# A change to a kernel

A Trainium2 kernel in raw Bass. Each change is traced through the code before it is run; then its result is given, and at the end why.

## The inputs

From the reference program:

~~~python
D_MODEL = 1024
BATCH = 1
SEQ = 512
DEPTH = 1
HEAD_DIM = 64
SWA_Q_HEADS = 8
SWA_KV_HEADS = 2
SWA_GROUP = SWA_Q_HEADS // SWA_KV_HEADS
WINDOW = 128
DIFF_HEADS = 4
DIFF_V_DIM = 2 * HEAD_DIM
SWA_WIDTH = SWA_Q_HEADS * HEAD_DIM
DIFF_WIDTH = DIFF_HEADS * DIFF_V_DIM
MIX_WIDTH = SWA_WIDTH + DIFF_WIDTH
QA_COLS = SWA_Q_HEADS * HEAD_DIM
KA_COLS = SWA_KV_HEADS * HEAD_DIM
VA_COLS = SWA_KV_HEADS * HEAD_DIM
QB_COLS = DIFF_HEADS * 2 * HEAD_DIM
KB_COLS = DIFF_HEADS * 2 * HEAD_DIM
VB_COLS = DIFF_HEADS * DIFF_V_DIM
IN_COLS = QA_COLS + KA_COLS + VA_COLS + QB_COLS + KB_COLS + VB_COLS
IN_SPLITS = (QA_COLS, QA_COLS + KA_COLS, QA_COLS + KA_COLS + VA_COLS,
             QA_COLS + KA_COLS + VA_COLS + QB_COLS,
             QA_COLS + KA_COLS + VA_COLS + QB_COLS + KB_COLS)
Q_BLOCK = 128
D_FF = 4 * D_MODEL
CONV_WIDTH = 3
EPS = 1e-6
N_HEADS = 16
ATTN_WIDTH = N_HEADS * HEAD_DIM
KV_LATENT = 128
IDX_HEADS = 8
IDX_DIM = 64
TOPK_MAX = 256
RNN_WIDTH = 1024
def setup_inputs(seed=0):
    out = dict(first_inputs(seed))
    for name, value in second_inputs(seed + 1).items():
        if name != "x":
            out[name + "_2"] = value
    return out
def setup_inputs(seed=0):
    import zlib
    import numpy as np
    out = dict(_drawn_inputs(seed))
    spreads = {}
    factors = {'diff_lq1': 8.0,
     'conv_b': 2.714,
     'norm_gain_2': 6.655,
     'b_merge_2': 37.799,
     'kv_norm_gain_2': 8.0,
     'idx_ln_gain_2': 8.0,
     'idx_ln_bias_2': 8.0,
     'conv_b_2': 24.26,
     'b_rg_a_2': 64.0,
     'b_rg_x_2': 64.0,
     'final_norm_gain_2': 31.111}
    for name, (base, spread) in spreads.items():
        noise = np.random.default_rng([zlib.crc32(name.encode()), seed]).standard_normal(out[name].shape)
        drawn = base * np.exp(spread * noise) if base else spread * noise
        out[name] = __import__('jax').numpy.asarray(drawn.astype(out[name].dtype))
    for name, factor in factors.items():
        out[name] = (out[name] * factor).astype(out[name].dtype)
    return out
~~~

## The kernel

This version passes the check below. Parts that the changes do not touch are left out, as marked.

~~~python
from contextlib import ExitStack
import concourse.bass as bass
from concourse import mybir
F32 = mybir.dt.float32
F32R = mybir.dt.float32r
I32 = mybir.dt.int32
ALU = mybir.AluOpType
ACT = mybir.ActivationFunctionType
AX_X = mybir.AxisListType.X
P = 128
S = 512
D = 1024
DC = D // P
NB = S // P
HD = 64
SWA_PAIRS = 4
DIFF_HEADS = 4
MLA_HEADS = 16
IDX_HEADS = 8
TOPK = 128
EPS = 1e-6
SCALE = HD ** -0.5
FAR = 1e30
LAMBDA_INIT = 0.2
SLOPES_1 = sorted([2.0 ** -(i + 1) for i in range(8)] + [2.0 ** -(0.5 * (2 * i + 1)) for i in range(4)], reverse=True)
SLOPES_2 = [2.0 ** (-8.0 * (i + 1) / MLA_HEADS) for i in range(MLA_HEADS)]
STAGES = [("in1", 3), ("fill1", 6), ("out1", 4), ("up0", 8), ("up1", 8), ("dn0", 4), ("up2", 8), ("dn1", 4),
          ("up3", 8), ("dn2", 4), ("dn3", 4), ("in2a", 7), ("xr", 4), ("rg", 8), ("wr", 4),
          ("ga", 4), ("mga", 4), ("ap", 4), ("out2", 4)]
FIRST, NPANELS = {}, 0
# ... lines 31 to 33 left out
LO_STAGES = ("up0", "up1", "dn0", "up2", "dn1", "up3", "dn2", "dn3", "rg")
LO_ON_DVE = [True] * 3 + [False] * (NPANELS - 3)
LO_ON_DVE[FIRST["in2a"][0]] = LO_ON_DVE[FIRST["in2a"][0] + 1] = True
for _name in LO_STAGES:
    for _p in range(FIRST[_name][0], FIRST[_name][0] + FIRST[_name][1]):
        LO_ON_DVE[_p] = True
FILL_TILES = [(6, 10), (14, 15), (7, 11), (16, 17), (8, 12), (9, 13)]
PAIR_HEADS = [(j, SWA_PAIRS + j) for j in range(SWA_PAIRS)]
COLS, NCOLS = {}, 0
for _name, _n in [("attn_pre", 8), ("swa_out", 4), ("subln", 1), ("attn_post", 8), ("ffn_pre", 8),
                  ("cw0", 64), ("cw1", 64), ("cw2", 64), ("cb", 64), ("ffn_post", 8), ("norm2", 8),
                  ("b_merge", 16), ("kv_norm", 1), ("ln_g", 1), ("ln_b", 1), ("rw", 32), ("rb", 8),
                  ("b_rg_a", 8), ("b_rg_x", 8), ("lru", 8), ("final", 8), ("sinks", 8)]:
    COLS[_name] = NCOLS
    NCOLS += _n
class Count:
    def __init__(self, sem):
        self.sem, self.n = sem, 0
    def __call__(self, ins):
        ins.then_inc(self.sem, 1)
        self.n = self.n + 1
def build(nc, panels, xT, cols_in, lamv_in, rgw_in, uk_in, uv_in, fin_in, out):
    spill = nc.dram_tensor("x2_spill", (P, DC, S), F32, kind="Internal").ap()
    with ExitStack() as ctx:
        KB = 1024
        ARENA0 = 16512 + 32
        def at(name, shape, kb, dt=F32):
            size = 4
            for n in shape[1:]:
                size *= n
            assert kb * KB + size <= 207.5 * KB, (name, kb, size)
            return nc.alloc_sbuf_tensor_at(name, shape, dt, offset=ARENA0 + int(kb * KB))
        def sem(name):
            return ctx.enter_context(nc.semaphore(name))
        XT = at("XT", [P, DC, S], 0)
        XH = at("XH", [P, DC, S], 16, F32R)
        XL = at("XL", [P, DC, S], 32, F32R)
        WH = at("WH", [P, 2, DC, 256], 48, F32R)
        WL = at("WL", [P, 2, DC, 256], 64, F32R)
        RAW = at("RAW", [P, 2, DC * 256], 80)
        PROJ = at("PROJ", [P, 18, S], 96)
        VA = at("VA", [P, NB, P], 132)
        VB = at("VB", [P, DIFF_HEADS, NB, P], 134)
        MIX = at("MIX", [P, DC, S], 142)
        SQ1 = at("SQ1", [P, DC, S], 142)
        NDS = at("NDS", [P, 256], 158)
        NECF = at("NECF", [P, S], 159)
        PD = [at(f"PD{k}", [P, 2, S], 162 + 4 * k) for k in range(3)]
        PTD = at("PTD", [P, 2, NB, S], 174)
        PTW = at("PTW", [P, 2, 2, NB * 256], 174)
        MR = at("MR", [P, S], 194)
        MSQ = at("MSQ", [P, DC, S], 96)
        Y1 = at("Y1", [P, DC, S], 142)
        Y4 = at("Y4", [P, NB, 2 * S], 162)
        SQY = at("SQY", [P, DC, S], 96)
        AH = at("AH", [P, 2, DC, S], 96, F32R)
        AL = at("AL", [P, 2, DC, S], 128, F32R)
        F4 = at("F4", [P, NB, 2 * S], 160)
        U = at("U", [P, 2, 2, S], 176)
        C = at("C", [P, 2, 2, S], 184)
        Z = at("Z", [P, 2, S], 192)
        SQF = at("SQF", [P, DC, S], 96)
        QT = at("QT", [P, 8, S], 96)
        CKV = at("CKV", [P, 2, S], 112)
        XR = at("XR", [P, 8, S], 118)
        GR = at("GR", [P, 8, S], 134)
        RH = at("RH", [P, 8, S], 118, F32R)
        RL = at("RL", [P, 8, S], 134, F32R)
        GA = at("GA", [P, 8, S], 150)
        MGA = [at(f"MGA{k}", [P, 2, S], kb) for k, kb in enumerate((4, 134, 138, 146))]
        OLO = at("OLO", [P, 8, S], 96, F32R)
        QI = at("QI", [P, 4, S], 150)
        QIH = at("QIH", [P, 4, S], 118, F32R)
        QIL = at("QIL", [P, 4, S], 126, F32R)
        KIH = at("KIH", [P, S], 134, F32R)
        KIL = at("KIL", [P, S], 136, F32R)
        CSQ = at("CSQ", [P, 2, S], 158)
        KC = at("KC", [P, S], 162)
        WXT = at("WXT", [P, S], 187)
        MD = at("MD", [P, 1152], 166)
        RLU = at("RLU", [P, 2, S], 191)
        XC = at("XC", [P, 2, 2, S], 171)
        RGT = at("RGT", [P, 4, 2, S], 179)
        M2 = at("M2", [P, 8, S], 171)
        SG = at("SG", [P, 2, S], 191)
        RGW = at("RGW", [P, 8, P], 0)
        UK = at("UK", [P, MLA_HEADS, HD], 8)
        UV = at("UV", [P, MLA_HEADS, HD], 12)
        PM = [at(f"PM{k}", [P, 2, S], kb) for k, kb in enumerate((118, 122, 0))]
        PTM = at("PTM", [P, 2, NB, S], 126)
        KT = at("KT", [P, 2, S], 142)
        SGA = at("SGA", [P, 2, S], 146)
        VV = at("VV", [P, 2, NB, P], 187)
        NEC = at("NEC", [P, P], 204)
        X3T = at("X3T", [P, NB, 2 * S], 150)
        OT = at("OT", [P, NB, 2 * S], 118)
        FG = at("FG", [P, 2 * S], 134)
        COL = at("COL", [P, NCOLS], 196)
        EC = at("EC", [P, S], 198)
        IDN = at("IDN", [P, P], 200)
        O1024 = at("O1024", [P, P], 200.5)
        O512 = at("O512", [P, P], 203)
        O128 = at("O128", [P, P], 203.5)
        R = at("R", [P, S], 201)
        DG = at("DG", [P, NB, P], 180)
        LV = at("LV", [P, 4, HD], 205)
        SM = at("SM", [P, 240], 206)
        PG = ctx.enter_context(nc.psum_tensor("PG", [P, 4, S], F32))
        PX = ctx.enter_context(nc.psum_tensor("PX", [P, 4, S], F32))
        BANKS = {"n2": [PX[:, 1, :], PX[:, 0, :], PX[:, 2, :], PG[:, 1, :], PX[:, 3, :], PG[:, 0, :]],
                 "n4": [PX[:, 0, :], PX[:, 1, :], PX[:, 2, :], PX[:, 3, :], PG[:, 0, :], PG[:, 1, :]]}
        for banks in BANKS.values():
            banks += banks[:2]
        TURN = {"n2": 0, "n4": 1, "n6": 2}
        OUT_ORDER = [(0, 0), (0, 1), (1, 0), (1, 1), (2, 0), (3, 0), (3, 1), (2, 1)]
        def col(name, k, n=1):
            return COL[:, COLS[name] + k:COLS[name] + k + n] if isinstance(k, int) else \
                COL[:, bass.ds(k + COLS[name], n)]
        SMN = [0]
        def small(n):
            SMN[0] += n
            assert SMN[0] <= 240
            return SM[:, SMN[0] - n:SMN[0]]
        LAM = small(1)
        LDOT = small(2)
        NEG_SP4 = small(8)
        POS_SP4 = small(8)
        HALF_B = small(16)
        HALF_M = small(16)
        SP = small(24)
        NSK = small(8)
        QSC = small(SWA_PAIRS)
        SUBLN = small(1)
        EPST = small(1)
        MX3 = small(6)
        ES = small(4)
        M8 = small(24)
        WX = small(32)
        NM3 = small(6)
        DEN3 = small(6)
        RTL = small(1)
        KSC = small(8)
        WORD = small(1)
        SSA = small(NB)
        SSB = small(NB)
        MSV = small(NB)
        MSR = small(NB)
        RTK = small(3 * NB)
        loaded_x = [sem(f"loaded_x{k}") for k in range(4)]
        loaded_lam = sem("loaded_lam")
        loaded_c = sem("loaded_c")
        loaded_b2 = sem("loaded_b2")
        loaded_f = sem("loaded_f")
        spilled = sem("spilled")
        reloaded = sem("reloaded")
        stored = sem("stored")
        raw_in = [sem("raw_in0"), sem("raw_in1")]
        w_hi = sem("w_hi")
        w_lo = sem("w_lo")
        panel_done = sem("panel_done")
        evac = sem("evac")
        consts = sem("consts")
        act_step = sem("act_step")
        dve_step = sem("dve_step")
        named = {}
        def once(name):
            if name not in named:
                named[name] = sem(name)
            return named[name]
        FIRST_TILES = [(0, 4), (0, 5), (0, 6), (1, 4)]
        IDX_PLACES = {3: {5 + 4 * n: n for n in range(3)}, 4: {3 + 4 * n: 3 + n for n in range(3)}}
        block = ctx.enter_context(nc.Block())
        def pairs(eng, name, step, skip=0):
            p0, n = FIRST[name]
            if n - skip >= 4:
                with eng.Fori(0, (n - skip) // 2) as i:
                    for b in range(2):
                        step(i * 2 + (p0 + skip + b), i * 2 + (skip + b), b, i)
            else:
                for k in range(skip, n - (n - skip) % 2):
                    step(p0 + k, k, (k - skip) % 2, None)
            if (n - skip) % 2:
                step(p0 + n - 1, n - 1, 0, None)
        def xT_chunks(k):
            return xT.rearrange("(c p) n -> p c n", p=P)[:, 2 * k:2 * k + 2, :]
        @block.sync
        def _(sp):
            sp.dma_start(RAW[:, 0, :], panels[0]).then_inc(raw_in[0], 16)
            for k in (2, 3):
                sp.dma_start(XT[:, 2 * k:2 * k + 2, :], xT_chunks(k)).then_inc(loaded_x[k], 16)
            sp.dma_start(RAW[:, 1, :], panels[1]).then_inc(raw_in[1], 16)
            sp.dma_start(LV[:], lamv_in).then_inc(loaded_lam, 16)
            with sp.Fori(1, NPANELS // 2) as i:
                for s in range(2):
                    sp.wait_ge(w_lo, i * 2 + (s - 1))
                    sp.dma_start(RAW[:, s, :], panels[bass.ds(i * 2 + s, 1), :, :].rearrange("a p n -> p (a n)"))\
                        .then_inc(raw_in[s], 16)
            for k, (t, f) in enumerate(OUT_ORDER):
                sp.wait_ge(once("out_ready"), k + 1)
                sp.dma_start(out[t * P:(t + 1) * P, f * S:(f + 1) * S], OT[:, t, f * S:(f + 1) * S]).then_inc(stored, 16)
            sp.wait_ge(stored, 128)
        @block.gpsimd
        def _(pool):
            pool.memset(O1024[:], 1.0 / 1024).then_inc(consts, 1)
            pool.memset(IDN[:], 0.0).then_inc(consts, 1)
            pool.wait_ge(consts, 2)
            pool.affine_select(out=IDN[:], in_=IDN[:], compare_op=ALU.not_equal, fill=1.0, base=0,
                               pattern=[[-1, P]], channel_multiplier=1).then_inc(consts, 1)
            dist_i = PD[0][:, 0, :]
            pool.iota(EC[:].bitcast(I32), pattern=[[-1, S]], base=(NB - 1) * P, channel_multiplier=1).then_inc(consts, 1)
            pool.wait_ge(consts, 4)
            pool.tensor_copy(dist_i, EC[:].bitcast(I32)).then_inc(consts, 1)
            pool.wait_ge(consts, 5)
            pool.affine_select(out=EC[:], in_=dist_i, compare_op=ALU.is_ge, fill=FAR,
                               base=(NB - 1) * P, pattern=[[-1, S]], channel_multiplier=1).then_inc(consts, 1)
            pool.wait_ge(consts, 6)
            pool.affine_select(out=PD[1][:, 0, 0:256], in_=EC[:, 2 * P:], compare_op=ALU.is_ge, fill=FAR,
                               base=-1, pattern=[[1, 256]], channel_multiplier=-1).then_inc(consts, 1)
            pool.memset(O512[:], 1.0 / 512).then_inc(consts, 1)
            pool.memset(O128[:], 1.0 / 128).then_inc(consts, 1)
            for p in range(2, NPANELS):
                if LO_ON_DVE[p]:
                    continue
                s = p % 2
                pool.wait_ge(w_hi, p + 1)
                if LO_ON_DVE[p - 1]:
                    pool.wait_ge(w_lo, p)
                for q in range(4):
                    piece = slice(512 * q, 512 * q + 512)
                    ins = pool.tensor_tensor(WL[:, s].rearrange("p a b -> p (a b)")[:, piece], RAW[:, s, piece],
                                             WH[:, s].rearrange("p a b -> p (a b)")[:, piece].bitcast(F32), ALU.subtract)
                ins.then_inc(w_lo, 1)
        @block.tensor
        def _(pe):
            def one_panel(p, s, xh=XH, xl=XL, ready=None, chunk_done=None, quarter_done=None, between={}, inner=None,
                          first=False):
                if not first:
                    pe.wait_ge(w_lo, p + 1)
                if not (isinstance(p, int) and p < 2):
                    pe.wait_ge(evac, p - 1)
                order = [(m, c) for m in range(2) for c in range(DC)]
                if ready is not None:
                    order = [(m, c) for c in range(DC) for m in range(2)]
                for m, c in order:
                    if ready is not None and m == 0:
                        pe.wait_ge(ready[0], ready[1] + c + 1)
                        if first and c == 2:
                            pe.wait_ge(once("first_lo"), 2)
                        if first and c == 4:
                            pe.wait_ge(w_lo, 1)
                    ms = slice(m * P, (m + 1) * P)
                    o = PG[:, 2 * s + m, :]
                    pe.matmul(o, WH[:, s, c, ms], xh[:, c, :], start=(c == 0), stop=False)
                    pe.matmul(o, WH[:, s, c, ms], xl[:, c, :], start=False, stop=False)
                    mm = pe.matmul(o, WL[:, s, c, ms], xh[:, c, :], start=False, stop=(c == DC - 1))
                    if chunk_done is not None and m == 1 and c < 2:
                        chunk_done(c)
                    if quarter_done is not None and (m, c) == (0, 3):
                        quarter_done()
                    if inner is not None and (m, c) == inner[0:2]:
                        inner[2]()
                    if (m, c) == (1, DC - 1):
                        mm.then_inc(panel_done, 1)
                    if m * DC + c in between:
                        idx_scores(between[m * DC + c])
            def panel_piece(p, piece):
                s = p % 2
                if piece == 0:
                    pe.wait_ge(w_lo, p + 1)
                    pe.wait_ge(evac, p - 1)
                passes = [(m, c, w, x) for m in range(2) for c in range(DC) for w, x in ((WH, XH), (WH, XL), (WL, XH))]
                for n in range(6 * piece, 6 * piece + 6):
                    m, c, w, x = passes[n]
                    mm = pe.matmul(PG[:, 2 * s + m, :], w[:, s, c, m * P:(m + 1) * P], x[:, c, :],
                                   start=(n % 24 == 0), stop=(n % 24 == 23))
                if piece == 7:
                    mm.then_inc(panel_done, 1)
            def gemm(name, xh=XH, xl=XL, ready=None, after={}, chunk_done=None, quarter={}):
                p0, _ = FIRST[name]
                peeled = 1 + max([-1, *after, *quarter, 0 if ready else -1, 1 if p0 == 0 else -1])
                for k in range(peeled):
                    one_panel(p0 + k, (p0 + k) % 2, xh, xl, ready if k == 0 else None, chunk_done if k == 0 else None,
                              quarter.get(k))
                    if k in after:
                        after[k]()
                pairs(pe, name, lambda p, k, b, i: one_panel(p, (p0 + peeled + b) % 2, xh, xl), peeled)
            def mean_square(name, parts, bank=1, warm=0):
                for k, (signal, value, tile) in enumerate(parts):
                    if warm and k == 2:
                        keep_warm(8)
                    pe.wait_ge(signal, value)
                    mm = pe.matmul(PX[:, bank, :], O1024[:], tile, start=(k == 0), stop=(k == len(parts) - 1))
                mm.then_inc(once(name + "_sum"), 1)
            def keep_warm(n):
                for _ in range(n):
                    pe.matmul(PX[:, 3, 0:P], O1024[:], O1024[:], start=True, stop=True)
            def gemm_norm(name, norm, src, ready, more={}, chunk_done=None):
                acc = once(norm + "_acc")
                sums = {0: lambda: mean_square(norm, [(acc, 1, src[:, 0, :])])}
                if chunk_done is None:
                    gemm(name, ready=(once(ready), 0), after={**sums, **more})
                else:
                    gemm(name, ready=(once(ready), 0), after=more, chunk_done=chunk_done, quarter={1: sums[0]})
            def down_panel(q, k):
                p = FIRST[f"dn{q}"][0] + k
                f, half = divmod(k, 2)
                pe.wait_ge(w_lo, p + 1)
                if half == 0:
                    pe.wait_ge(evac, p - 2)
                for t in range(NB):
                    o = PG[:, (t + 2) % NB, :] if f else PX[:, t, :]
                    ts = slice(t * P, (t + 1) * P)
                    for c in range(4):
                        wh, wl = (w[:, p % 2].rearrange("p a b -> p (a b)")[:, c * S:(c + 1) * S] for w in (WH, WL))
                        ah, al = (a[:, q % 2, 4 * half + c, ts] for a in (AH, AL))
                        pe.matmul(o, ah, wh, start=(half == 0 and c == 0), stop=False)
                        pe.matmul(o, al, wh, start=False, stop=False)
                        mm = pe.matmul(o, ah, wl, start=False, stop=(half == 1 and c == 3))
                    if half == 1 and t < NB - 1:
                        mm.then_inc(once("dn_tile"), 1)
                mm.then_inc(panel_done, 1)
            def turn_back(norm, y, c, tiles):
                for t in tiles:
                    o = BANKS[norm][c][:, t * P:(t + 1) * P]
                    src = y[:, t, c * P:(c + 1) * P]
                    mm = pe.matmul(o, src, DG[:, t, :], start=True, stop=True)
                if NB - 1 in tiles:
                    mm.then_inc(once("tok_turned"), 1)
            def turn_all(norm, y, last_out):
                pe.wait_ge(once("tok_factor"), 4 * TURN[norm] + 2)
                for c in range(4):
                    turn_back(norm, y, c, (0, 1))
                pe.wait_ge(once("tok_factor"), 4 * TURN[norm] + 3)
                for c in range(4):
                    turn_back(norm, y, c, (2,))
                pe.wait_ge(once("tok_factor"), 4 * TURN[norm] + 4)
                for c in range(4):
                    turn_back(norm, y, c, (3,))
                turn_back(norm, y, 4, range(NB))
                last_out()
                turn_back(norm, y, 5, range(NB))
            def turn_rest(norm, y, new):
                def chunk_done(c):
                    pe.wait_ge(once(new), c + 1)
                    turn_back(norm, y, 6 + c, range(NB))
                return chunk_done
# ... lines 380 to 386 left out
            def turn_values(t, bank):
                tile = 5 if t == 0 else 13 + t
                for b in range(NB):
                    mm = pe.transpose(PX[:, bank, b * P:(b + 1) * P], PROJ[:, tile, b * P:(b + 1) * P], IDN[:])
                mm.then_inc(once("v_turned"), 1)
# ... lines 392 to 432 left out
                    if t == 0:
                        pe.wait_ge(once("mix_split"), c + 1)
                    mm = out_pass(PX[:, 1 + t % 2, :], p, t % 4, c, 0)
                if half == 1:
                    mm.then_inc(panel_done if t % 4 == 3 else once("low_tile"), 1)
            def high_chunk(c, tiles):
                p = FIRST["out1"][0] + 2
                if c == 4:
                    pe.wait_ge(w_lo, p + 1)
                    pe.wait_ge(once("att_logits"), 62 if tiles[0] == 0 else 64)
                pe.wait_ge(once("mix_split"), c + 1)
                for t in tiles:
                    mm = out_pass(PG[:, t, :], p, t, c, 4)
                return mm
            def swa_scores(w):
                j, qb = divmod(w, NB)
                if w >= 2:
                    pe.wait_ge(once("att_logits"), 2 * w - 2)
                for m in range(2):
                    rows = slice(m * HD, (m + 1) * HD)
                    keys = slice(max(qb - 1, 0) * P, (qb + 1) * P)
                    mm = pe.matmul(PG[:, 2 * (w % 2) + m, 0:P if qb == 0 else 256], PROJ[rows, j, qb * P:(qb + 1) * P],
                                   PROJ[rows, 4, keys], start=True, stop=True)
                mm.then_inc(once("att_s"), 1)
            def diff_scores(w):
                h, qb = divmod(w - 16, NB)
                if qb == 0:
                    pe.wait_ge(evac, FIRST["fill1"][0] + (1, 3, 5, 6)[h])
                pe.wait_ge(once("att_logits"), 2 * w - 2)
                n = (qb + 1) * P
                for m in range(2):
                    rows = slice(m * HD, (m + 1) * HD)
                    mm = pe.matmul(PG[:, 2 * (w % 2) + m, 0:n], PROJ[rows, 6 + h, qb * P:(qb + 1) * P],
                                   PROJ[rows, 10 + h, 0:n], start=True, stop=True)
                mm.then_inc(once("att_s"), 1)
            def att_turn(w):
                qb = w % NB
                pe.wait_ge(once("att_probs"), w + 1)
                if w >= 1:
                    pe.wait_ge(once("att_copied"), w)
                if w < 16:
                    for m in range(2):
                        for b in range(1 if qb == 0 else 2):
                            to = m * 256 + (P if qb == 0 else b * P)
                            mm = pe.transpose(PX[:, 0, to:to + P], PD[w % 3][:, m, b * P:(b + 1) * P], IDN[:])
                else:
                    for kb in range(qb + 1):
                        mm = pe.transpose(PX[:, 0, kb * P:(kb + 1) * P], PD[w % 3][:, 0, kb * P:(kb + 1) * P], IDN[:])
                mm.then_inc(once("att_turned"), 1)
            def swa_pv(j):
                pe.wait_ge(once("att_copied"), NB * j + NB)
                if j == 0:
                    pe.wait_ge(once("v_copied"), 1)
                else:
                    pe.wait_ge(once("swa_out"), j)
                for kb in range(NB):
                    n = 256 if kb < NB - 1 else P
                    for m in range(2):
                        rows = slice(m * HD, (m + 1) * HD)
                        mm = pe.matmul(PX[rows, 3, kb * P:kb * P + n], VA[:, kb, rows], PTW[:, j % 2, m, kb * 256:kb * 256 + n],
                                       start=(kb == 0), stop=(kb == NB - 1), skip_group_check=True)
                mm.then_inc(once("swa_pv"), 1)
            def mix_sums(k):
                if k == 0:
                    pe.wait_ge(consts, 9)
                    pe.wait_ge(once("v_copied"), 5)
                    pe.wait_ge(once("mix_acc"), 1)
                else:
                    pe.wait_ge(once("mix_r"), k)
                    pe.wait_ge(once("mix_sq"), k + 4)
                if k == 3:
                    pe.wait_ge(once("low_out"), 6)
                pe.matmul(PX[:, 3 if k < 3 else 1, :], O128[:] if k else O512[:], MSQ[:, 3 + k if k else 0, :], start=True,
                          stop=True).then_inc(once("mix_sum"), 1)
            def diff_pv(h):
                pe.wait_ge(once("att_copied"), 16 + NB * h + NB)
                if h == 0:
                    pe.wait_ge(once("swa_out"), 4)
                else:
                    pe.wait_ge(once("diff_out"), h)
                for kb in range(NB):
                    mm = pe.matmul(PX[:, 3, kb * P:], VB[:, h, kb, :], PTD[:, h % 2, kb, kb * P:],
                                   start=(kb == 0), stop=(kb == NB - 1), skip_group_check=True)
                mm.then_inc(once("diff_pv"), 1)
            fill_piece(0)
            fill_piece(1)
            pe.wait_ge(evac, FIRST["in1"][0] + 3)
            swa_scores(0)
            swa_scores(1)
            turn_values(0, 1)
            for w in range(32):
                for v in (w + 2, w + 3) if w % 2 == 0 and w + 2 < 32 else ():
                    swa_scores(v) if v < 16 else diff_scores(v)
                if w < 20 and w % NB == 0 and w >= NB:
                    swa_pv(w // NB - 1)
                if w < 23:
                    fill_piece(2 * w + 2)
                    fill_piece(2 * w + 3)
                elif w < 31:
                    low_piece(2 * (w - 23))
                    low_piece(2 * (w - 23) + 1)
                else:
                    high_chunk(4, (0, 1))
                if w == 19:
                    mix_sums(0)
                att_turn(w)
                if w % NB == 0 and w >= 20:
                    diff_pv(w // NB - 5)
                if w in (9, 10, 16, 17):
                    t = {9: 1, 10: 2, 16: 3, 17: 4}[w]
                    pe.wait_ge(evac, FIRST["fill1"][0] + (2 if t < 3 else 4))
                    pe.wait_ge(once("v_copied"), t)
                    turn_values(t, 1)
                if w >= 22 and w % NB == 2:
                    mix_sums((w - 18) // NB)
            high_chunk(4, (2, 3))
            diff_pv(3)
            high_chunk(5, (0, 1, 2))
            mix_sums(4)
            high_chunk(5, (3,))
            high_chunk(6, range(4))
            p = FIRST["out1"][0] + 3
            pe.wait_ge(w_lo, p + 1)
            pe.wait_ge(evac, p - 1)
            for t, c in FIRST_TILES:
                out_pass(PX[:, (0, 2)[t], :], p, t, c, 4)
            high_chunk(7, range(4)).then_inc(panel_done, 1)
            for t in range(NB):
                if t == 3:
                    pe.wait_ge(evac, p)
                o = PX[:, (0, 2, 3)[t], :] if t < 3 else PG[:, 0, :]
                for c in range(4, DC):
                    if (t, c) not in FIRST_TILES:
                        mm = out_pass(o, p, t, c, 4)
                mm.then_inc(once("y1_tile") if t < 3 else panel_done, 1)
            turn_all("n2", Y4, lambda: pe.wait_ge(evac, FIRST["out1"][0] + 4))
            def unit_turn(pre, src, u, qb, maps):
                pe.wait_ge(once(pre + "_probs"), u + 1)
                if u >= 1:
                    pe.wait_ge(once(pre + "_copied"), u)
                for m in range(maps):
                    for kb in range(qb + 1):
                        mm = pe.transpose(PX[:, m, kb * P:(kb + 1) * P], src[u % 3][:, m, kb * P:(kb + 1) * P], IDN[:])
                mm.then_inc(once(pre + "_turned"), 1)
            gemm_norm("up0", "n3", SQY, "x2_split", chunk_done=turn_rest("n2", Y4, "x2_new"))
            gemm("up1")
            for q, nxt in enumerate(["up2", "up3", None, None]):
                pe.wait_ge(once("a_lo"), 8 * (q + 1))
                for k in range(4):
                    down_panel(q, k)
                if nxt:
                    gemm(nxt)
            turn_all("n4", F4, lambda: pe.wait_ge(evac, FIRST["dn3"][0] + 4))
            def kv_sums():
                pe.wait_ge(once("ki_raw"), 1)
                pe.matmul(PX[:, 3, :], O128[:], CKV[:, 1, :], start=True, stop=True).then_inc(once("ln_mean"), 1)
                pe.wait_ge(once("kv_sq"), 1)
                pe.matmul(PX[:, 1, :], O128[:], CSQ[:, 0, :], start=True, stop=True).then_inc(once("kv_sum"), 1)
            def ln_sums():
                pe.wait_ge(once("ln_sq"), 1)
                pe.matmul(PX[:, 2, :], O128[:], CSQ[:, 1, :], start=True, stop=True).then_inc(once("ln_sum"), 1)
            def turns():
                pe.wait_ge(evac, FIRST["in2a"][0] + 1)
                pe.wait_ge(once("ln_x"), 1)
                for b in range(NB):
                    mm = pe.transpose(PX[:, 3, b * 8:(b + 1) * 8], WXT[HD:HD + 8, b * P:(b + 1) * P], IDN[HD:HD + 8, HD:HD + 8])
                mm.then_inc(once("wx_turned"), 1)
            def idx_scores(v):
                qb, two_pairs = v // 2 + 1, v % 2
                n = (qb + 1) * P
                pe.wait_ge(once("idx_split"), 3)
                if v >= 1:
                    pe.wait_ge(once("idx_relu"), 4 * v)
                for j in range(2):
                    pair = 2 * two_pairs + j
                    for k, (q, key) in enumerate(((QIH, KIH), (QIH, KIL), (QIL, KIH))):
                        for m in range(2):
                            rows = slice(m * HD, (m + 1) * HD)
                            mm = pe.matmul(PX[:, 2 * j + m, 0:n], q[rows, pair, qb * P:(qb + 1) * P], key[rows, 0:n],
                                           start=(k == 0), stop=(k == 2))
                            if k == 2:
                                mm.then_inc(once("idx_s"), 1)
            p0 = FIRST["in2a"][0]
            acc = once("n5_acc")
            one_panel(p0, p0 % 2, ready=(once("x3_split"), 0), chunk_done=turn_rest("n4", F4, "x3_new"))
            one_panel(p0 + 1, (p0 + 1) % 2,
                      quarter_done=lambda: mean_square("n5", [(acc, 1, SQF[:, 0, :])]), inner=(1, 4, kv_sums))
            one_panel(p0 + 2, p0 % 2, quarter_done=ln_sums)
            turns()
            for k in range(3, 7):
                one_panel(p0 + k, (p0 + k) % 2, between=IDX_PLACES.get(k, {}))
            gemm("xr")
            p0 = FIRST["rg"][0]
            pe.wait_ge(loaded_b2, 48)
            for t in range(4):
                pe.wait_ge(once("rg_conv"), 2 * t + 2)
                if t >= 1:
                    pe.wait_ge(once("rg_ti"), t)
                for m in range(2):
                    for h in range(2):
                        rows = slice(h * HD, (h + 1) * HD)
                        mm = pe.matmul(PX[:, 2 * m + h, :], RGW[rows, 2 * t + m, :], XC[rows, t % 2, m, :], start=True, stop=True)
                mm.then_inc(once("rg_proj"), 1)
                one_panel(p0 + 2 * t, p0 % 2)
                one_panel(p0 + 2 * t + 1, (p0 + 1) % 2)
            gemm("wr", RH, RL, ready=(once("rg_lo"), 0))
            def filler(u):
                k, piece = divmod(u, 8)
                m, quarter = divmod(piece, 4)
                p = FIRST["ga"][0] + 1 + k
                s = p % 2
                if piece == 0:
                    pe.wait_ge(w_lo, p + 1)
                    pe.wait_ge(evac, p)
                    if k == 0:
                        pe.wait_ge(once("mla_k"), 2)
                elif piece == 4:
                    pe.wait_ge(once("fill_out"), k + 1)
                for c in (2 * quarter, 2 * quarter + 1):
                    for w, x in ((WH, XH), (WH, XL), (WL, XH)):
                        mm = pe.matmul(PX[:, 2, :], w[:, s, c, m * P:(m + 1) * P], x[:, c, :],
                                       start=(c == 0 and w is WH and x is XH), stop=(c == DC - 1 and w is WL))
                if piece == 3:
                    mm.then_inc(once("fill_half"), 1)
                elif piece == 7:
                    mm.then_inc(panel_done, 1)
            def mla_keys(g, bank):
                lhs = UK[:, 2 * g:2 * g + 2, :].rearrange("p a b -> p (a b)")
                pe.matmul(PX[:, bank, :], lhs, CKV[:, 0, :], start=True, stop=True).then_inc(once("mla_kp"), 1)
            def mla_values(g, bank):
                rhs = UV[:, 2 * g:2 * g + 2, :].rearrange("p a b -> p (a b)")
                for kb in range(NB):
                    mm = pe.matmul(PX[:, bank, kb * P:(kb + 1) * P], CKV[:, 0, kb * P:(kb + 1) * P], rhs,
                                   start=True, stop=True)
                mm.then_inc(once("mla_vp"), 1)
            def mla_scores(u):
                g, qb = divmod(u, NB)
                if qb == 0:
                    pe.wait_ge(once("mla_k"), g + 1)
                if u >= 2:
                    pe.wait_ge(once("mla_logits"), 2 * u - 2)
                n = (qb + 1) * P
                for m in range(2):
                    rows = slice(m * HD, (m + 1) * HD)
                    mm = pe.matmul(PG[:, 2 * ((u + 1) % 2) + m, 0:n], QT[rows, g, qb * P:(qb + 1) * P],
                                   KT[rows, g % 2, 0:n], start=True, stop=True)
                mm.then_inc(once("mla_s"), 1)
            def mla_pv(g):
                pe.wait_ge(once("mla_copied"), NB * g + NB)
                pe.wait_ge(once("mla_v"), g + 1)
                for kb in range(NB):
                    for m in range(2):
                        rows = slice(m * HD, (m + 1) * HD)
                        mm = pe.matmul(PX[rows, 3, kb * P:], VV[:, g % 2, kb, rows], PTM[:, m, kb, kb * P:],
                                       start=(kb == 0), stop=(kb == NB - 1), skip_group_check=True)
                mm.then_inc(once("mla_pv"), 1)
            pe.wait_ge(once("rg_ti"), 4)
            pe.wait_ge(once("kv_done"), 1)
            mla_keys(0, 3)
            mla_keys(1, 2)
            mla_values(0, 1)
            def first_scores():
                pe.wait_ge(evac, FIRST["ga"][0])
                mla_scores(0)
            one_panel(FIRST["ga"][0], FIRST["ga"][0] % 2, inner=(1, 2, first_scores))
            filler(0)
            pe.wait_ge(evac, FIRST["ga"][0] + 1)
            mla_scores(1)
            pe.wait_ge(once("mla_v"), 1)
            for u in range(32):
                g, qb = divmod(u, NB)
                if u % 2 == 0 and u + 2 < 32:
                    mla_scores(u + 2)
                    mla_scores(u + 3)
                if qb == 0 and g >= 1:
                    mla_pv(g - 1)
                if u + 1 < 32:
                    filler(u + 1)
                unit_turn("mla", PM, u, qb, 2)
                if qb == 1 and g + 2 < 8:
                    if g >= 1:
                        pe.wait_ge(once("mla_y"), g)
                    mla_keys(g + 2, 3)
                if qb == 2 and g + 1 < 8:
                    if g + 2 < 8:
                        pe.wait_ge(once("mla_k"), g + 3)
                    else:
                        pe.wait_ge(once("mla_y"), g)
                    mla_values(g + 1, 3)
            def last_values():
                pe.wait_ge(once("mla_y"), 7)
                mla_pv(7)
            pe.wait_ge(once("mla_logits"), 64)
            for k in range(1, 4):
                one_panel(FIRST["mga"][0] + k, (FIRST["mga"][0] + k) % 2, quarter_done=last_values if k == 1 else None)
            def turn_x3(f):
                def turn():
                    if f == 0:
                        pe.wait_ge(reloaded, 16)
                    else:
                        pe.wait_ge(once("x3_copied"), NB)
                    for t in range(NB):
                        for c in range(4):
                            mm = pe.transpose(PX[:, t, c * P:(c + 1) * P], XT[:, 4 * f + c, t * P:(t + 1) * P], IDN[:])
                        mm.then_inc(once("x3_turned"), 1)
                return turn
            def last_panel(k):
                p = FIRST["out2"][0] + k
                f, half = divmod(k, 2)
                pe.wait_ge(w_lo, p + 1)
                if k < 2:
                    pe.wait_ge(once("m_split"), 4 * k + 4)
                if half == 0:
                    if f == 0:
                        pe.wait_ge(once("x3_copied"), 2 * NB)
                    else:
                        pe.wait_ge(evac, p - 2)
                for t in range(NB):
                    o = PG[:, t, :] if f else PX[:, t, :]
                    ts = slice(t * P, (t + 1) * P)
                    for c in range(4):
                        wh, wl = (w[:, p % 2].rearrange("p a b -> p (a b)")[:, c * S:(c + 1) * S] for w in (WH, WL))
                        xh, xl = (x[:, 4 * half + c, ts] for x in (XH, XL))
                        pe.matmul(o, xh, wh, start=(half == 0 and c == 0), stop=False)
                        pe.matmul(o, xl, wh, start=False, stop=False)
                        mm = pe.matmul(o, xh, wl, start=False, stop=(half == 1 and c == 3))
                    if half == 1 and t < NB - 1:
                        mm.then_inc(once("dn_tile"), 1)
                mm.then_inc(panel_done, 1)
            p0 = FIRST["ap"][0]
            for k in range(4):
                one_panel(p0 + k, (p0 + k) % 2, RH, OLO, ready=(once("o_split"), 0) if k == 0 else None,
                          quarter_done=turn_x3(k - 2) if k >= 2 else None)
            for k in range(4):
                last_panel(k)
        @block.scalar
        def _(act):
            step_ = Count(act_step)
            def hi(p, s, turn):
                act.wait_ge(raw_in[s], turn * 16 + 16)
                act.activation(WH[:, s].rearrange("p a b -> p (a b)"), RAW[:, s, :], ACT.Copy).then_inc(w_hi, 1)
            def hi_ahead(p):
                act.wait_ge(panel_done, p + 1)
                if p + 2 < NPANELS:
                    hi(p + 2, p % 2, (p + 2) // 2)
# ... lines 778 to 786 left out
            def factor(name, dst, bank=1, count=1):
                act.preload_act_table_set("natural_log")
                act.wait_ge(once(name + "_sum"), count)
                step_(act.activation(dst, PX[:, bank, :], ACT.Ln, bias=EPST))
                act.wait_ge(act_step, step_.n)
                act.activation(dst, dst, ACT.Exp, scale=-0.5).then_inc(once(name + "_r"), 1)
            def half_squares(norm, y, t, f, dump):
                act.activation(dump[:, 4 * f + t, :], y[:, t, f * S:(f + 1) * S], ACT.Square,
                               accum_out=(SSB if f else SSA)[:, t:t + 1]).then_inc(once("tok_sum"), 1)
# ... lines 796 to 808 left out
            def squares(name, dst, src, parts=range(4)):
                for k in parts:
                    act.activation(dst[:, 2 * k:2 * k + 2, :], src[:, 2 * k:2 * k + 2, :], ACT.Square)\
                        .then_inc(once(name + "_sq"), 1)
# ... lines 813 to 847 left out
            def copy_values(t, bank):
                act.wait_ge(once("v_turned"), t + 1)
                dst = VA[:].rearrange("p a b -> p (a b)") if t == 0 else VB[:, t - 1].rearrange("p a b -> p (a b)")
                act.activation(dst, PX[:, bank, :], ACT.Copy).then_inc(once("v_copied"), 1)
# ... lines 852 to 874 left out
            def unit_copy(pre, dst, u, qb, maps):
                act.wait_ge(once(pre + "_turned"), u + 1)
                for m in range(maps):
                    ins = act.activation(dst(m, qb), PX[:, m, 0:(qb + 1) * P].rearrange("p (a b) -> p a b", b=P), ACT.Copy)
                ins.then_inc(once(pre + "_copied"), 1)
            def mix_square(k):
                act.wait_ge(once("diff_out") if k else once("swa_out"), k if k else 4)
                for c in range(4) if k == 0 else [3 + k]:
                    act.activation(MSQ[:, c, :], MIX[:, c, :], ACT.Square).then_inc(once("mix_sq"), 1)
            def mix_hi(k, tiles=None):
                for c in tiles or [3 + k]:
                    act.wait_ge(once("mix_y"), c + 1)
                    act.activation(XH[:, c, :], MIX[:, c, :], ACT.Copy).then_inc(once("mix_hi"), 1)
# ... lines 888 to 930 left out
                def conv0(c, k, b, p):
                    act.wait_ge(evac, p + 1)
                    for m in range(2):
                        ins = act.activation(C[:, b, m, :], U[:, b, m, :], ACT.Identity,
                                             bias=col("cb", k + 32 * m), scale=col("cw2", k + 32 * m))
                    ins.then_inc(once("conv0"), 1)
                def a_hi(c, n, b):
                    act.wait_ge(once("a_ready"), n)
                    act.activation(AH[:, q % 2, c, :] if isinstance(c, int) else
                                   AH[:, q % 2, bass.ds(c, 1), :].rearrange("p a n -> p (a n)"),
                                   Z[:, b, :], ACT.Copy).then_inc(once("a_hi"), 1)
                def tanh(n, b):
                    act.wait_ge(once("inner"), n)
                    act.activation(Z[:, b, :], Z[:, b, :], ACT.Tanh, scale=0.7978845608028654).then_inc(once("tanh"), 1)
# ... lines 945 to 1002 left out
            for k in range(3, 7):
                for u in [4 * v + m for v in IDX_PLACES.get(k, {}).values() for m in range(4)]:
                    n = (u // 8 + 2) * P
                    act.wait_ge(once("idx_s"), u + 1)
# ... lines 1007 to 1016 left out
            def conv0(t):
                if t >= 2:
                    act.wait_ge(once("rg_ix"), t - 1)
                for m in range(2):
                    act.activation(XC[:, t % 2, m, :], XR[:, 2 * t + m, :], ACT.Identity, bias=col("rb", 2 * t + m),
                                   scale=col("rw", 24 + 2 * t + m)).then_inc(once("rg_conv0"), 1)
            def y_hi(t):
                act.wait_ge(once("rg_y"), t + 1)
                act.activation(RH[:, 2 * t:2 * t + 2, :], RGT[:, 1], ACT.Copy).then_inc(once("rg_hi"), 1)
# ... lines 1026 to 1078 left out
            def tanh_ga(k):
                act.wait_ge(evac, FIRST["ga"][0] + k + 1)
                act.activation(SGA[:], GA[:, 2 * k:2 * k + 2, :], ACT.Tanh, scale=0.5).then_inc(once("sig_ga"), 1)
            def copy_keys(g, bank):
                act.wait_ge(once("mla_kp"), g + 1)
                act.activation(KT[:, g % 2, :], PX[:, bank, :], ACT.Copy, scale=KSC[:, g:g + 1]).then_inc(once("mla_k"), 1)
            def copy_mla_values(g, bank):
                act.wait_ge(once("mla_vp"), g + 1)
                act.activation(VV[:, g % 2].rearrange("p a b -> p (a b)"), PX[:, bank, :], ACT.Copy)\
                    .then_inc(once("mla_v"), 1)
# ... lines 1089 to 1152 left out
        def _(dve):
            step_ = Count(dve_step)
            def link(ins):
                step_(ins)
                dve.wait_ge(dve_step, step_.n)
            def add_pairs(name, sq, last):
                for k in range(1, last + 1):
                    dve.wait_ge(once(name + "_sq"), k + 1)
                    link(dve.tensor_tensor(sq[:, 0:2, :], sq[:, 0:2, :], sq[:, 2 * k:2 * k + 2, :], ALU.add))
                dve.tensor_tensor(sq[:, 0, :], sq[:, 0, :], sq[:, 1, :], ALU.add).then_inc(once(name + "_acc"), 1)
# ... lines 1163 to 1171 left out
            def psum_of(p0b):
                s = p0b % 2
                return PG[:, 2 * s:2 * s + 2, :]
            def lo(s, hi_count):
                dve.wait_ge(w_hi, hi_count)
                dve.tensor_tensor(WL[:, s].rearrange("p a b -> p (a b)"), RAW[:, s, :],
                                  WH[:, s].rearrange("p a b -> p (a b)").bitcast(F32), ALU.subtract).then_inc(w_lo, 1)
            def lo_ahead(p):
                if p + 2 < NPANELS and LO_ON_DVE[p + 2]:
                    if not LO_ON_DVE[p + 1]:
                        dve.wait_ge(w_lo, p + 2)
                    lo(p % 2, p + 3)
            def evac_stage(name, out, p0=None):
                p0, n = FIRST[name]
                def step(p, k, b, i):
                    dve.wait_ge(panel_done, p + 1)
                    out(k, psum_of(p0 + b), b).then_inc(evac, 1)
                    if name in LO_STAGES:
                        lo((p0 + b) % 2, p + 3)
                pairs(dve, name, step)
            def two(buf, k, off=0):
                if isinstance(k, int):
                    return buf[:, 2 * k + off:2 * k + off + 2, :]
                return buf[:, bass.ds(k * 2 + off, 2), :]
            def rr():
                return R[:].rearrange("p (a n) -> p a n", a=1).broadcast_to([P, 2, S])
# ... lines 1198 to 1319 left out
            def swa_out(j):
                dve.wait_ge(once("swa_pv"), j + 1)
                dve.tensor_copy(MIX[:, j, :], PX[:, 3, :]).then_inc(once("swa_out"), 1)
            def mix_scale(k, tiles=None):
                dve.wait_ge(once("mix_r"), k + 1)
                for c in tiles or [3 + k]:
                    dve.scalar_tensor_tensor(out=MIX[:, c, :], in0=MIX[:, c, :],
                                             scalar=col("swa_out", c) if k == 0 else SUBLN,
                                             in1=MR[:], op0=ALU.mult, op1=ALU.mult).then_inc(once("mix_y"), 1)
            def mix_lo(k, tiles=None):
                for c in tiles or [3 + k]:
                    dve.wait_ge(once("mix_hi"), c + 1)
                    dve.tensor_tensor(XL[:, c, :], MIX[:, c, :], XH[:, c, :].bitcast(F32), ALU.subtract)\
                        .then_inc(once("mix_split"), 1)
            def diff_out(h):
                dve.wait_ge(once("diff_pv"), h + 1)
                dve.tensor_copy(MIX[:, 4 + h, :], PX[:, 3, :]).then_inc(once("diff_out"), 1)
# ... lines 1337 to 1370 left out
            def first_half(norm):
                dve.wait_ge(once("tok_sum"), 8 * TURN[norm] + NB)
                dve.tensor_scalar(MSV, SSA, 1.0 / 1024, EPS, ALU.mult, ALU.add).then_inc(once("tok_half"), 1)
# ... lines 1374 to 1425 left out
                def one(buf, c):
                    return buf[:, q % 2, c, :] if isinstance(c, int) else \
                        buf[:, q % 2, bass.ds(c, 1), :].rearrange("p a n -> p (a n)")
                def a_mult(n, b):
                    dve.wait_ge(once("tanh"), n)
                    link(dve.scalar_tensor_tensor(out=Z[:, b, :], in0=Z[:, b, :], scalar=1.0, in1=C[:, b, 0, :],
                                                  op0=ALU.add, op1=ALU.mult))
                    dve.scalar_tensor_tensor(out=Z[:, b, :], in0=Z[:, b, :], scalar=0.5, in1=C[:, b, 1, :],
                                             op0=ALU.mult, op1=ALU.mult).then_inc(once("a_ready"), 1)
                def a_lo(c, n, b):
                    dve.wait_ge(once("a_hi"), n)
                    dve.tensor_tensor(one(AL, c), Z[:, b, :], one(AH, c).bitcast(F32), ALU.subtract)\
                        .then_inc(once("a_lo"), 1)
# ... lines 1439 to 1529 left out
            OFF = {1: 0, 2: 256, 3: 640}
# ... lines 1531 to 1540 left out
            def settled():
                dve.wait_ge(dve_step, step_.n)
                dve.memset(WORD, 0.0)
# ... lines 1544 to 1563 left out
            def in2a_out(t, dst):
                dve.wait_ge(panel_done, p0 + t + 1)
                dve.tensor_tensor(dst, psum_of(p0 + t), rr(), ALU.mult).then_inc(evac, 1)
# ... lines 1567 to 1581 left out
            dve.tensor_tensor(QIL[:, 0:2, :], QI[:, 0:2, :], QIH[:, 0:2, :].bitcast(F32), ALU.subtract)\
                .then_inc(once("idx_split"), 1)
            dve.wait_ge(once("ln_r"), 1)
            dve.wait_ge(once("ln_x"), 1)
# ... lines 1586 to 1592 left out
            dve.wait_ge(once("ki_done"), 1)
            dve.tensor_tensor(KIL[:], CKV[:, 1, :], KIH[:].bitcast(F32), ALU.subtract).then_inc(once("idx_split"), 1)
            in2a_out(2, two(QI, 1))
            dve.wait_ge(once("wx_turned"), 1)
# ... lines 1597 to 1599 left out
            dve.tensor_tensor(QIL[:, 2:4, :], QI[:, 2:4, :], QIH[:, 2:4, :].bitcast(F32), ALU.subtract)\
                .then_inc(once("idx_split"), 1)
            for t in range(3, 7):
                for u in [4 * v + m for v in IDX_PLACES.get(t, {}).values() for m in range(4)]:
                    idx_add(u)
                if t == 5:
# ... lines 1606 to 1621 left out
            def rg_y(t):
                tt = slice(2 * t, 2 * t + 2)
                dve.scalar_tensor_tensor(out=i_, in0=XR[:, tt, :], scalar=0.5, in1=GR[:, tt, :],
                                         op0=ALU.mult, op1=ALU.mult).then_inc(once("rg_y"), 1)
            def rg_lo(t):
                tt = slice(2 * t, 2 * t + 2)
                dve.wait_ge(once("rg_hi"), t + 1)
                dve.tensor_tensor(RL[:, tt, :], i_, RH[:, tt, :].bitcast(F32), ALU.subtract).then_inc(once("rg_lo"), 2)
            def mr_out(t):
                dve.wait_ge(panel_done, p0 + 2 * t + 2)
                dve.tensor_tensor(two(GA, t), psum_of(p0 + 1), rr(), ALU.mult).then_inc(evac, 1)
                lo_ahead(p0 + 2 * t + 1)
# ... lines 1634 to 1683 left out
            def ga_out(k):
                p = FIRST["ga"][0] + k
                dve.wait_ge(panel_done, p + 1)
                dve.tensor_tensor(two(GA, k), psum_of(p), rr(), ALU.mult).then_inc(evac, 1)
# ... lines 1688 to 1695 left out
            def silu_ga(k):
                dve.wait_ge(once("sig_ga"), k + 1)
                dve.wait_ge(evac, FIRST["ga"][0] + k + 1)
                dve.scalar_tensor_tensor(out=two(GA, k), in0=SGA[:], scalar=1.0, in1=two(GA, k),
                                         op0=ALU.add, op1=ALU.mult).then_inc(once("silu_ga"), 1)
# ... lines 1701 to 1719 left out
            def mla_gate(g):
                dve.wait_ge(once("mla_pv"), g + 1)
                dve.wait_ge(once("silu_ga"), g // 2 + 1)
                dve.scalar_tensor_tensor(out=GA[:, g, :], in0=PX[:, 3, :], scalar=0.5, in1=GA[:, g, :],
                                         op0=ALU.mult, op1=ALU.mult).then_inc(once("mla_y"), 1)
# ... lines 1725 to 1772 left out
            def store(t, f):
                fs = slice(f * S, (f + 1) * S)
                dve.scalar_tensor_tensor(out=OT[:, t, fs], in0=X3T[:, t, fs], scalar=RTK[:, 3 * t + 2:3 * t + 3],
                                         in1=FG[:, fs], op0=ALU.mult, op1=ALU.mult).then_inc(once("out_ready"), 1)
# ... lines 1777 to 1797 left out
def kernel(**inputs):
# ... lines 1799 to 1803 left out
    def panel(w):
        n = w.shape[1] // 256
        return w.reshape(8, 128, n, 256).transpose(2, 1, 0, 3).reshape(n, 128, 2048)
# ... lines 1807 to 1812 left out
    def quarters(w):
        return np.stack([w[512 * k:512 * k + 512, 512 * n:512 * n + 512].reshape(4, 128, 512).transpose(1, 0, 2).reshape(128, 2048)
                         for k in range(2) for n in range(2)])
# ... lines 1816 to 1819 left out
    def inter(x, y):
        x, y = panel(x), panel(y)
        return np.stack([x, y], 1).reshape(2 * x.shape[0], 128, 2048)
    def halves(w):
        return quarters(w)[[0, 2, 1, 3]]
# ... lines 1825 to 1832 left out
    def cols(v):
        return v.reshape(-1, 128).T
# ... lines 1835 to 1856 left out
    args = [nc.dram_tensor(k, v.shape, mybir.dt.from_np(v.dtype), kind="ExternalInput").ap() for k, v in arrays.items()]
    args.append(nc.dram_tensor("out", (512, 1024), F32, kind="ExternalOutput").ap())
# ... lines 1859 to 1862 left out
~~~

## The check

Each version is built for the chip and then run in the instruction-level simulator with its race detector on. The run must end, and the outputs must be finite and agree with the reference within bounds. A version can fail by a data race, a semaphore race, a deadlock, NaN or inf, wrong values, a read of memory that it has not written, or a refusal by the build. The simulator fills memory that was never written with NaN and refuses most reads of bytes that still belong to an earlier tile.

## Change 1, to the kernel above

~~~diff
--- before.py
+++ after.py
@@ -201,7 +201,7 @@
                 named[name] = sem(name)
             return named[name]
         FIRST_TILES = [(0, 4), (0, 5), (0, 6), (1, 4)]
-        IDX_PLACES = {3: {5 + 4 * n: n for n in range(3)}, 4: {3 + 4 * n: 3 + n for n in range(3)}}
+        IDX_PLACES = {3: {4 + 4 * n: n for n in range(3)}, 4: {2 + 4 * n: 3 + n for n in range(3)}}
         block = ctx.enter_context(nc.Block())
         def pairs(eng, name, step, skip=0):
             p0, n = FIRST[name]
@@ -600,7 +600,8 @@
             def idx_scores(v):
                 qb, two_pairs = v // 2 + 1, v % 2
                 n = (qb + 1) * P
-                pe.wait_ge(once("idx_split"), 3)
+                if v < 2:
+                    pe.wait_ge(once("idx_split"), 2 + v)
                 if v >= 1:
                     pe.wait_ge(once("idx_relu"), 4 * v)
                 for j in range(2):
~~~

### Trace

1. Hunk one changes `IDX_PLACES`: in in2a panel 3, v=0,1,2 move from slots 5,9,13 to 4,8,12; in panel 4, v=3,4,5 move from 3,7,11 to 2,6,10. Hunk two changes the PE wait in `idx_scores`: `idx_split` >= 3 becomes `2 + v`, and only for v=0 and v=1. Buffers touched are QIH, QIL, KIH, KIL and all four banks of PX.

2. Slots. `one_panel` looks up `between[m * DC + c]` over m=0..1, c=0..7, so keys 0..15 exist. With `ready` None the order is m outer. Keys 4, 8, 12 fall after (0,4), (1,0), (1,4); keys 2, 6, 10 after (0,2), (0,6), (1,2). All six calls still run, in order v=0..5. ScalarE and VectorE use only `.values()`, which are unchanged, so their u sequences still match.

3. Does v=0 read an unwritten operand? VectorE increments `idx_split` three times: after QIL[:, 0:2], after `KIL[:]`, and after QIL[:, 2:4]. v=0 has qb=1, two_pairs=0, pairs 0 and 1, n=256. It reads QIH/QIL tiles 0 and 1 plus KIH/KIL. Value 2 covers both QIL[0:2] and KIL. QIH[0:2] and KIH are inputs of those two subtractions, and `ki_done` precedes the second. The operands are ready.

4. v=1 has two_pairs=1, pairs 2 and 3, and waits for 3, which covers QIL[2:4]. v=2..5 have no `idx_split` wait, but PE has already passed value 3 at v=1 and the count never falls. The operand side is closed.

5. Deadlock? v=1 now stands at slot 8 of panel 3 and needs the third split, which needs `in2a_out(2)`, hence panel 2 done, and `wx_turned`, issued by `turns()` before panel 3. Neither needs panel 3 finished. For v=3 at slot 2 of panel 4, `idx_relu` >= 12 comes from v=0..2, whose scores are all in panel 3. No cycle appears in the printed waits.

6. PX reuse between calls: v waits for `idx_relu` >= 4*v, so v=1 waits for 4, v=2 for 8, v=5 for 20. That part is untouched.

7. What else did value 3 protect for v=0? It has no `idx_relu` wait. It writes `PX[:, 2 * j + m, 0:n]`: j=0 gives banks 0 and 1, j=1 gives banks 2 and 3, columns 0:256. Just before, `turns()` transposes WXT into `PX[:, 3, b * 8:(b + 1) * 8]`, columns 0:32 of bank 3, and increments `wx_turned`.

8. Who consumes those columns? VectorE order is: KIL subtract (`idx_split` 2), `in2a_out(2, two(QI, 1))`, `dve.wait_ge(once("wx_turned"), 1)`, three left-out lines, QIL[2:4] subtract (`idx_split` 3). The only printed wait on `wx_turned` is here; its purpose is to read the turned weights from bank 3, into WX. The exact read is in the left-out lines, but it must follow that wait. Formerly the third increment came behind it, so v=0 came after the read. Value 2 is incremented ahead of the wait and proves nothing about the read.

9. Could another wait order it? Panel 3 waits `evac` >= p-1 = p0+2, which is panels p0 and p0+1 evacuated. `in2a_out(2)` makes p0+3, and the read is after even that. Panel 3's `w_lo` >= p0+4 is a GpSimd split: LO_ON_DVE is set only for p0 and p0+1 of in2a. It follows `w_hi`, whose `hi_ahead(p0+1)` waits panel_done p0+2. No printed edge there comes from VectorE's weight read. The `idx_relu` wait is absent at v=0. The next `idx_split` wait, value 3, comes only at v=1, after v=0 has already overwritten bank 3.

10. Is PE's time between `turns()` and slot 4 enough? Five chunks of three 512-column matmuls pass, yet elapsed time is no ordering. VectorE must first run `in2a_out(2)`. Also, the Trainium skill's PSUM page says a TensorE write and a VectorE read in one bank and quadrant must be kept apart by a semaphore, by bank and not by address; here even columns 0:32 overlap.

11. Other banks at v=0: bank 2 held the ln sum, read before `ln_r`, which precedes KIL. Bank 1 held the kv sum; its ScalarE reader's place is not printed, so nothing is concluded.

12. Weighing: operand readiness and deadlock close. The lost edge is between VectorE's read of the turned weights in PX bank 3 and v=0's matmuls into bank 3. A detector of unordered accesses should report this before any effect on values. The remaining doubt is the unseen lines around the read. The forecast is a data race.

Verdict before the run: it fails with a data race (chance of passing: 9 in 100).

### Result

The version failed with a data race.

~~~text
PsumBankConflict: PSUM bank conflict (core 0): PE WRITE(PX) and the earlier DVE READ(PX) both use PSUM bank 7, partitions 0-31, and nothing orders them: the earlier instruction is DVE instruction #876 and engine PE is only synchronized with DVE instructions through #874.
Prior Instruction I-8747 : DVE TensorScalarPtr wait:S[wx_turned]>=1 out=[dt.float32@SM_128_set+123:[[240, 128], [1, 32]]] in=[dt.float32@PX_set+1536:[[2048, 128], [1, 32]], 1] op0=AluOpType.mult reverse0=False op1=AluOpType.bypass reverse1=False apply_transpose=False is_tensor_scalar_addr=False is_scalar_tensor_tensor=False is_tensor_tensor_scan=False negate_second_output=False  update:S[dve_step]++1
Current Instruction I-3116 :  PE Matmult out=[dt.float32@PX_set+1536:[[2048, 128], [1, 256]]] in=[dt.float32r@KIH_94_set+32768:[[512, 64], [1, 256]], dt.float32r@QIH_92_set+131712:[[2048, 64], [1, 128]]] start_tensor_calc=True stop_tensor_calc=False tile_size=(64, 128) tile_position=(64, 0) 
~~~

## Trying a fix

Step 8 found this fault. PSUM bank 7 is `PX[:, 3, :]`: DVE #876, the TensorScalarPtr behind `wx_turned`, reads its 32 columns, and v=0's j=1, m=1 Matmult overwrites them. Hunk two's value 2 lets PE know DVE only through #874. The repair must order j=1 behind value 3.

~~~diff
--- before.py
+++ after.py
@@ -601,9 +601,9 @@
                 qb, two_pairs = v // 2 + 1, v % 2
                 n = (qb + 1) * P
-                if v < 2:
-                    pe.wait_ge(once("idx_split"), 2 + v)
                 if v >= 1:
                     pe.wait_ge(once("idx_relu"), 4 * v)
                 for j in range(2):
+                    if v == 0:
+                        pe.wait_ge(once("idx_split"), 2 + j)
                     pair = 2 * two_pairs + j
                     for k, (q, key) in enumerate(((QIH, KIH), (QIH, KIL), (QIL, KIH))):
~~~

At v=0, j=0 still starts at value 2 and writes banks 0 and 1, which the failing run passed before the message. j=1 now waits for value 3, incremented behind the weight read, before banks 2 and 3; v=1 inherits it. Value 3 needs panel 2 and `turns()`, both issued earlier, so no cycle shows. The doubt left is a fault at the moved slots that this one hid, and it looks small. Chance of passing: 90 in 100.

The patched version passed the check.

The pass confirms that value 3 before j=1 orders the bank 3 write behind the weight read, and that j=0 may start at value 2 in slot 4; the patched version was not run on a chip. The patch cures the fault and keeps both the slot move and the early start of v=0's first pair. It gives up the early start of the second pair, of which the bank 2 matmuls wait too, though the message named only bank 3.

## Why change 1 failed

The rule is the Trainium skill's PSUM page's: two engines on one bank and quadrant need a semaphore order. Before the change, `pe.wait_ge(once("idx_split"), 3)` at v=0 gave it, because the third increment follows the read of the turned weights.

A chip could be harmed too: if the accesses overlap, that page gives a `PSUM_COLLISION` and wrong read data, and if the matmul comes first, the turned weights are overwritten. How often that timing occurs was not tried.

The trace in hindsight. The forecast was right. Steps 7 to 9 decided it, and they hold. Step 8 inferred the read from its wait, since the instruction is in left-out lines; the message confirms it, including the destination in SM. Step 11's claim that the ln sum was read before `ln_r` rests on ScalarE lines that are not printed, and it left bank 1 open. The patched version writes bank 1 at v=0 behind value 2, in slot 4, and passed the check, so the check found no conflict there.

To carry over. When a semaphore wait is lowered to the count that covers a matmul's operands, list what the engine that increments the semaphore does between the new and old counts. Check whether one of those instructions reads or writes a PSUM bank and quadrant that the matmul will write, and whether another wait still orders the two.
